# A change to a kernel

A Trainium2 kernel in raw Bass. Each change is traced through the code before it is run; then its result is given, and at the end why.

## The inputs

From the reference program:

~~~python
D_MODEL = 1024
BATCH = 1
SEQ = 1024
DEPTH = 1
N_MIXERS = 4
EPS = 1e-6
CONV_WIDTH = 31
HGRN_EXPAND = 128
HGRN_HEADS = D_MODEL // HGRN_EXPAND
HGRN_CHUNK = 64
POOL_WINDOWS = (2, 4, 8, 16)
POOL_GROUPS = len(POOL_WINDOWS)
POOL_DIM = D_MODEL // POOL_GROUPS
SB_HEADS = 16
SB_HEAD_DIM = D_MODEL // SB_HEADS
SB_BLOCK = 128
MOE_GROUPS = 4
MOE_EXPERTS_PER_GROUP = 8
MOE_EXPERTS = MOE_GROUPS * MOE_EXPERTS_PER_GROUP
MOE_TOP_K = 2
MOE_HIDDEN = D_MODEL // 2
MOE_BLOCK = 128
ATT_HEADS = 8
ATT_KV_HEADS = 2
ATT_HEAD_DIM = 128
ATT_GROUP = ATT_HEADS // ATT_KV_HEADS
ROPE_THETA = 500000.0
ROPE_FRACTION = 4
IDX_HEADS = 4
IDX_DIM = 64
TOPK_MAX = 256
Q_BLOCK = 128
SSM_EXPAND = 2
SSM_D_INNER = SSM_EXPAND * D_MODEL
SSM_HEAD_DIM = 64
SSM_HEADS = SSM_D_INNER // SSM_HEAD_DIM
SSM_GROUPS = 4
SSM_STATE = 128
SSM_CONV = 4
SSM_CHUNK = 128
N_BRANCHES = 2
ATT_Q_DIM = ATT_HEADS * ATT_HEAD_DIM
ATT_KV_DIM = ATT_KV_HEADS * ATT_HEAD_DIM
IDX_ROT_DIM = IDX_DIM // ROPE_FRACTION
def setup_inputs(seed=0):
    out = dict(first_inputs(seed))
    for name, value in second_inputs(seed + 1).items():
        if name != "x":
            out[name + "_2"] = value
    return out
def setup_inputs(seed=0):
    import zlib
    import numpy as np
    out = dict(_drawn_inputs(seed))
    spreads = {}
    factors = {'ada_b': 2.866,
     'norm_mix_g': 4.386,
     'norm_ffn_g': 2.873,
     'conv_b_in': 8.0,
     'conv_b_dw': 7.505,
     'conv_ln_g': 4.34,
     'conv_ln_b': 8.0,
     'moe_b_rg': 8.0,
     'moe_b_re': 8.0,
     'ada_b_2': 8.0,
     'q_norm_g_2': 8.0,
     'k_norm_g_2': 8.0,
     'idx_k_ln_g_2': 8.0,
     'idx_k_ln_b_2': 154.79,
     'conv_b_2': 8.0,
     'd_skip_2': 5.383,
     'ssm_norm_g_2': 3.398}
    for name, (base, spread) in spreads.items():
        noise = np.random.default_rng([zlib.crc32(name.encode()), seed]).standard_normal(out[name].shape)
        drawn = base * np.exp(spread * noise) if base else spread * noise
        out[name] = jnp.asarray(drawn.astype(out[name].dtype))
    for name, factor in factors.items():
        out[name] = (out[name] * factor).astype(out[name].dtype)
    return out
~~~

## The kernel

This version passes the check below. Parts that the changes do not touch are left out, as marked.

~~~python
import numpy as np
from contextlib import ExitStack
import concourse.bass as bass
from concourse import mybir
F32 = mybir.dt.float32
I32 = mybir.dt.int32
U32 = mybir.dt.uint32
BF16 = mybir.dt.bfloat16
F16 = mybir.dt.float16
ALU = mybir.AluOpType
ACT = mybir.ActivationFunctionType
AX = mybir.AxisListType
P = 128
D = 1024
S = 1024
KC = D // P
TT = S // P
HALF = 512
EPS = 1e-6
CONV = 31
GROUPS, PER_GROUP = 4, 8
EXPERTS = GROUPS * PER_GROUP
FFN = D // 2
ROUTE_ROWS = 2 * S // P + EXPERTS
BLOCK = P // 2
SLOT_BLOCKS = 2 * S // BLOCK + EXPERTS
TABLE_ROWS = SLOT_BLOCKS + 1
HEADS, KV_HEADS, HD = 8, 2, 128
IDX_HEADS, IDX_DIM = 4, 64
TOPK = 256
# ... lines 31 to 33 left out
GW = HPG * SSM_HD
# ... lines 35 to 40 left out
EARLY_GATES = 8
EARLY_Z = 2
W_UP = 256.0
# ... lines 44 to 61 left out
    freq = [np.power(500000.0, -(2.0 * np.arange(n // 2) / n)) for n in (HD // 4, IDX_DIM // 4)]
# ... lines 63 to 75 left out
        self.nc, self.ctx, self.ins, self.sems = nc, ctx, ins, []
    def sb(self, name, shape, dtype=F32, ctx=None):
        return (ctx or self.ctx).enter_context(self.nc.sbuf_tensor(name, shape, dtype))
    def ps(self, name, shape, dtype=F32, ctx=None):
        return (ctx or self.ctx).enter_context(self.nc.psum_tensor(name, shape, dtype))
    def sem(self, name):
        self.sems.append(self.nc.alloc_semaphore(name))
        return self.sems[-1]
# ... lines 84 to 89 left out
    def pv(self, name, i=0, n=1):
        at = PV_AT[name] + i
        return self.params[:, at:at + n]
def chain(eng, sem):
    count = [0]
    def step(ins):
        count[0] += 1
        ins.then_inc(sem, 1)
        eng.wait_ge(sem, count[0])
    return step
def product(nc, out, lhsT, rhs, start, stop):
    (lh, ll), (rh, rl) = lhsT, rhs
    nc.tensor.matmul(out, lhsT=lh, rhs=rh, start=start, stop=False)
    nc.tensor.matmul(out, lhsT=lh, rhs=rl, start=False, stop=False)
    return nc.tensor.matmul(out, lhsT=ll, rhs=rh, start=False, stop=stop)
def part(pair, *index):
    return tuple(pair[(slice(None), n, *index)] for n in range(2))
# ... lines 107 to 124 left out
def modulation_products(k, step, w, sums, j, rows=range(KC)):
    for c in rows:
        scale = k.csilu[:, int(j >= 6 * D // HALF), c:c + 1]
# ... lines 128 to 138 left out
        last = k.nc.tensor.matmul(out[:, col:col + 1], lhsT=sums[:, m * P:(m + 1) * P],
                                  rhs=k.const("ones")[:, 0:1], start=True, stop=True)
# ... lines 141 to 147 left out
    nc, ins = k.nc, k.ins
# ... lines 149 to 159 left out
        dve_step = k.sem("mod_dve_step")
# ... lines 161 to 266 left out
def high_part(nc, out, w):
    return nc.scalar.activation(out, w, ACT.Copy, scale=W_UP)
def low_part(nc, out, w, high):
    return nc.vector.scalar_tensor_tensor(out, in0=w, scalar=W_UP, in1=high, op0=ALU.mult, op1=ALU.subtract)
# ... lines 271 to 274 left out
    nc, ins = k.nc, k.ins
    with ExitStack() as ctx:
        w, w_in = k.cw, k.cw_in
        ada_slot = k.late_slot
        ws, high, low = k.cws, k.cws_high, k.cws_low
        b_up, b_ph = k.sb("cb_up", [P, KC], ctx=ctx), k.sb("cb_ph", [P, CG, KC], ctx=ctx)
        u, sig = k.sb("cu", [P, S], ctx=ctx), k.steps[:, :, :, :].rearrange("p n t h -> p (n t h)")[:, 0:S]
# ... lines 282 to 292 left out
        h_high, h_low = k.sem("c_h_high"), k.sem("c_h_low")
        ada_in, ada_used = k.sem("c_ada_in"), k.sem("c_ada_used")
        mm_done, sig_done, u_done, small, dve_step = (k.sem(f"c_{n}") for n in ("mm", "sig", "u", "small", "dve"))
        u_high, u_low, u_stored, y_out, y_stored = (k.sem(f"c_{n}") for n in (
            "u_high", "u_low", "u_stored", "y_out", "y_stored"))
        u_in, y_in = [k.sem(f"c_u_in{i}") for i in range(2)], [k.sem(f"c_y_in{i}") for i in range(2)]
        part_means, shift_sb, centred, squared, summed = (k.sem(f"c_{n}") for n in (
            "part_means", "shift_sb", "centred", "squared", "summed"))
# ... lines 301 to 305 left out
        last = KC - 1
# ... lines 307 to 432 left out
            def split(i):
                act.wait_ge(w_in[i % 2], 32 * (i // 2 + 1))
                if i >= 2:
                    act.wait_ge(mm_done, i - 1)
                high_part(nc, ws[:, 0, i % 2], w[:, i % 2]).then_inc(high, 1)
# ... lines 438 to 476 left out
            def split(i):
                dve.wait_ge(high, i + 1)
                low_part(nc, ws[:, 1, i % 2].rearrange("p a c q -> p (a c q)"),
                         w[:, i % 2].rearrange("p a c q -> p (a c q)"),
                         ws[:, 0, i % 2].rearrange("p a c q -> p (a c q)")).then_inc(low, 1)
# ... lines 482 to 557 left out
    nc, ins, w = k.nc, k.ins, k.next_w
# ... lines 559 to 562 left out
        sb = lambda n, s, d=F32: k.sb(f"f_{n}", s, d, ctx=ctx)
# ... lines 564 to 580 left out
        w_in = [k.sem(f"f_w_in{c}") for c in range(KC)]
        ada_in = [k.sem(f"f_ada_in{i}") for i in range(3)]
        (mean_done, mean_free, centred, squared, sq_used, var_sb, std_done, scaled, activated, h_high, h_low) = (
            k.sem(f"f_{n}") for n in ("mean_done", "mean_free", "centred", "squared", "sq_used", "var_sb", "std_done",
                                      "scaled", "activated", "h_high", "h_low"))
        (gain_ready, bias_mm, gate_mm, gate_sb, high, low, mm_done, gated_done, added) = (
            k.sem(f"f_{n}") for n in ("gain_ready", "bias_mm", "gate_mm", "gate_sb", "high", "low", "mm_done",
                                      "gated_done", "added"))
# ... lines 589 to 593 left out
        k.x_stored = nc.alloc_semaphore("x_stored")
        block = ctx.enter_context(nc.Block())
        y = lambda h, c: k.y[:, c, h * HALF:(h + 1) * HALF]
        hT = lambda n, h, c: k.hT[:, n, c, h * HALF:(h + 1) * HALF]
# ... lines 598 to 923 left out
            def normalise(t):
                act.wait_ge(row_rstd, t + 1)
                if t == 0:
                    act.wait_ge(low, KC)
                    act.wait_ge(ada_used, 2)
                if t >= 4:
                    act.wait_ge(k.normed_stored[t % 4], 16 * (t // 4))
                    act.wait_ge(turned, 2 * (t - 3))
                nc.scalar.activation(normed[:, t % 4, :].rearrange("p (c q) -> p q c", c=KC),
                                     k.x_tok[:, t, :].rearrange("p (q c) -> p q c", c=KC), ACT.Copy, scale=ss[:, t:t + 1]) \
                    .then_inc(normed_ready, 1)
                act.wait_ge(normed_ready, t + 1)
                act.dma_start(k.normed_dram[t * P:(t + 1) * P, :], normed[:, t % 4, :]).then_inc(k.normed_stored[t % 4], 16)
# ... lines 937 to 1004 left out
def router_stage(k):
    nc, ins = k.nc, k.ins
    NL = GROUPS + EXPERTS
    with ExitStack() as ctx:
        sb = lambda n, s, d=F32: k.sb(f"r_{n}", s, d, ctx=ctx)
# ... lines 1010 to 1015 left out
        c1, m1, m2, e2, gp = (sb(n, [P, TT]) for n in ("c1", "m1", "m2", "e2", "gp"))
        cnt, nb, cum, start, one = (sb(n, [P, EXPERTS]) for n in ("cnt", "nb", "cum", "start", "one"))
        dfull = sb("dfull", [P, TT, EXPERTS])
        dest_f, blk, low = sb("dest_f", [P, 2, TT]), sb("blk", [P, 2, TT]), sb("low", [P, 2, TT])
# ... lines 1020 to 1027 left out
        mask_ready, pos_done, hot, tab_done, tables16, dve_step = (k.sem(f"r_{n}") for n in (
            "mask_ready", "pos_done", "hot", "tab_done", "tables16", "dve_step"))
        desc_g, desc_e = rows[:, 0:GROUPS], rows[:, GROUPS:NL]
# ... lines 1031 to 1036 stand in the diff
            load_down(k, sp, 2)
# ... lines 1038 to 1141 left out
            nc.gpsimd.tensor_copy(before16[:, :], k.const("before")).then_inc(tables16, 1)
            nc.gpsimd.tensor_copy(ones16[:, :], k.const("ones")).then_inc(tables16, 1)
WEIGHT_SLOTS = 3
UNIT = KC * FFN
# ... lines 1146 to 1157 left out
def alloc_expert_weights(k):
# ... lines 1159 to 1162 left out
    k.g_in, k.u_in, k.d_in = ([k.nc.alloc_semaphore(f"m_{n}_in{i}") for i in range(WEIGHT_SLOTS)] for n in ("g", "u", "d"))
# ... lines 1164 to 1172 left out
def experts_stage(k):
# ... lines 1174 to 1176 left out
    with ExitStack() as ctx:
        sb = lambda n, s, d=F32: k.sb(f"m_{n}", s, d, ctx=ctx)
# ... lines 1179 to 1186 left out
        x_in, idx_ready, xt_done, xt_sb, gu_done, sg_done, hid_done, ht_done, ht_sb, y_done, y_read, y_stored = (
# ... lines 1188 to 1193 stand in the diff
        def end(eng, e):
            return eng.value_load(k.block_end[0:1, e:e + 1], min_val=e + 1, max_val=SLOT_BLOCKS)
# ... lines 1196 to 1248 left out
        def _(pe):
# ... lines 1250 to 1288 left out
            for e in range(EXPERTS):
                behind = end(pe, e)
                pe.wait_ge(k.g_in[e % WEIGHT_SLOTS], 16 * (e // WEIGHT_SLOTS + 1))
# ... lines 1292 to 1298 left out
                first = behind
# ... lines 1300 to 1305 stand in the diff
                    nc.scalar.activation(sg[:, i, :], gu_ps[i][g_rows, 0:FFN // 2], ACT.Silu).then_inc(sg_done, 1)
# ... lines 1307 to 1310 left out
                act.wait_ge(y_read, n + 2)
# ... lines 1312 to 1322 stand in the diff
                dve.wait_ge(xt_done, n + 1)
                for c in range(KC):
# ... lines 1325 to 1330 stand in the diff
                for i in range(2):
# ... lines 1332 to 1336 left out
                dve.wait_ge(y_stored, 32 * n + 32)
                nc.vector.tensor_tensor(y[:, :], y_ps[:, :], k.gate_half[:, :], ALU.mult).then_inc(y_read, 1)
def alloc_routing(k, ctx):
    k.dest = k.sb("dest", [P, 2, TT], U32, ctx=ctx)
    k.row_gain, k.row_gain_in, k.row_gain_out = (k.sb("row_gain", [P, 2, KC], ctx=ctx), k.nc.alloc_semaphore("row_gain_in"),
                                                 k.nc.alloc_semaphore("row_gain_out"))
# ... lines 1343 to 1346 left out
    k.block_end = k.sb("block_end", [P, EXPERTS], I32, ctx=ctx)
# ... lines 1348 to 1361 left out
ROPE_A, ROPE_I = HD // 4 // 2, IDX_DIM // 4 // 2
# ... lines 1363 to 1370 left out
def tokens_stage(k):
    nc, ins = k.nc, k.ins
    with ExitStack() as ctx:
        sb = lambda n, s, d=F32: k.sb(f"q_{n}", s, d, ctx=ctx)
# ... lines 1375 to 1378 left out
        final = cells(k, rest_at + KC * rest, D)
# ... lines 1380 to 1384 left out
        full = cells(k, 3 * S, S).rearrange("p (c q) -> p c q", c=KC)
        row0, row1 = sb("row0", [P, 2, D]), sb("row1", [P, D])
        stat, rstd = sb("stat", [P, 2, 2]), sb("rstd", [P, 2, 2])
        sums = sb("sums", [P, 2, 2])
# ... lines 1389 to 1399 stand in the diff
            .rearrange("p (a b d) -> p a b d", a=2, b=2)
# ... lines 1401 to 1415 stand in the diff
        gain, shift = k.gain[:, 2 * KC:3 * KC], k.mod[:, 6 * KC:7 * KC]
        bank_of = lambda n: (n // 4 + 2) % 4
# ... lines 1418 to 1425 stand in the diff
            sp.dma_start(lnr[:, 0, :], ins["idx_ln_g"].partition_broadcast(P)).then_inc(small_in, 16)
            sp.dma_start(lnr[:, 1, :], ins["idx_ln_b"].partition_broadcast(P)).then_inc(small_in, 16)
# ... lines 1428 to 1433 stand in the diff
        def _(pe):
            def turn(t):
# ... lines 1436 to 1438 left out
                if t >= 4:
                    pe.wait_ge(tr_out, 4 * (t - 3))
# ... lines 1441 to 1444 left out
            def transposes(t):
                pe.wait_ge(ready, t + 1)
                if t:
                    pe.wait_ge(tr_out, 4 * t)
# ... lines 1449 to 1470 left out
            for c in range(KC):
                pe.wait_ge(high, c + 1)
# ... lines 1473 to 1478 left out
            for t in range(1, TT):
                tile_in(t)
                for n in range(4):
                    if n == 3 and t + 2 < TT:
                        turn(t + 2)
                    pe.wait_ge(raw_done, 5 * (t - 1) + evac[n])
# ... lines 1485 to 1490 stand in the diff
            def split(c):
                act.wait_ge(k.tok_in[c], 16)
                w = token_weights(k, c)
                high_part(nc, w_q[:, 0, c, :], w[:, 0:S])
                high_part(nc, w_rest[:, 0, c, :], w[:, S:TOKEN_COLS]).then_inc(high, 1)
            def squares(t):
                act.wait_ge(summed, t + 1)
                nc.scalar.activation(row1[:, :], k.x_tok[:, t, :], ACT.Square,
                                     accum_out=sums[:, t % 2, 0:1]).then_inc(x_squared, 1)
            def weighed_squares(t):
                act.wait_ge(weighed, t + 1)
                act.wait_ge(x_squared, t + 1)
                nc.scalar.activation(row1[:, :], row0[:, t % 2], ACT.Square,
                                     accum_out=sums[:, t % 2, 1:2]).then_inc(w_squared, 1)
            def roots(t):
                act.wait_ge(var2, t + 1)
                nc.scalar.activation(stat[:, t % 2], stat[:, t % 2], ACT.Sqrt).then_inc(std2, 1)
            def residual(t):
                act.wait_ge(normed, t + 1)
                nc.scalar.activation(row0[:, t % 2], row0[:, t % 2], ACT.Copy,
                                     scale=rstd[:, t % 2, 0:1]).then_inc(second, 1)
# ... lines 1512 to 1523 left out
            def evacuate(t, n):
                a, b = spans[n]
                act.wait_ge(mm_done, 4 * t + n + 1)
                if n == 2:
                    nc.scalar.activation(raw[:, t % 2, a:a + 256], mm[n][:, 0:256], ACT.Copy,
                                         scale=1.0 / W_UP).then_inc(raw_done, 1)
                    nc.scalar.activation(k.v_tok[:, t, :], mm[n][:, 256:512], ACT.Copy,
                                         scale=1.0 / W_UP).then_inc(raw_done, 1)
                    return
                at = a if n < 2 else a - V_COLS
                nc.scalar.activation(raw[:, t % 2, at:at + b - a], mm[n][:, 0:b - a], ACT.Copy,
                                     scale=1.0 / W_UP).then_inc(raw_done, 1)
            def out(t):
                span = slice(t * P, (t + 1) * P)
                for n in range(4):
                    act.wait_ge(tr_done, 4 * t + n + 1)
# ... lines 1540 to 1545 left out
                    else:
# ... lines 1547 to 1564 stand in the diff
            split(6)
            roots(1)
            residual(1)
            split(7)
            high_tokens(1)
            squares(2)
# ... lines 1571 to 1584 stand in the diff
                nc.scalar.activation(ss[:, t % 2], ss[:, t % 2], ACT.Sqrt).then_inc(std, 1)
                act.wait_ge(inverse, t + 1)
                for h in range(QK_HEADS):
# ... lines 1588 to 1603 stand in the diff
                if t >= 2:
                    pool.wait_ge(x_stored[t % 2], 16 * (t // 2))
                nc.gpsimd.indirect_dma_start(
                    out=row0[:, t % 2, :], out_offset=None, in_=k.slot_out,
                    in_offset=bass.IndirectOffsetOnAxis(ap=k.dest_nat[:, 0, t:t + 1], axis=0)).then_inc(row0_in[t % 2], 16)
            def fetch1(t):
                if t:
                    pool.wait_ge(w_squared, t)
                nc.gpsimd.indirect_dma_start(
                    out=row1[:, :], out_offset=None, in_=k.slot_out,
                    in_offset=bass.IndirectOffsetOnAxis(ap=k.dest_nat[:, 1, t:t + 1], axis=0)).then_inc(row1_in, 16)
            def weigh(t):
                pool.wait_ge(summed, t + 1)
# ... lines 1617 to 1624 stand in the diff
                qk = raw[:, t % 2, 0:QK_COLS]
                pool.wait_ge(raw_done, 5 * t + 3)
# ... lines 1627 to 1652 stand in the diff
            v = nc.vector
            def split(c):
                dve.wait_ge(high, c + 1)
                w = token_weights(k, c)
                low_part(nc, w_q[:, 1, c, :], w[:, 0:S], w_q[:, 0, c, :])
                low_part(nc, w_rest[:, 1, c, :], w[:, S:TOKEN_COLS], w_rest[:, 0, c, :]).then_inc(low, 1)
            def add_rows(t):
                x = k.x_tok[:, t, :]
                if t == 0:
                    dve.wait_ge(k.x_natural, 16)
                    dve.wait_ge(k.nat_in, 64)
                dve.wait_ge(row0_in[t % 2], 16 * (t // 2 + 1))
                step(v.scalar_tensor_tensor(x, in0=row0[:, t % 2], scalar=k.gates_nat[:, 0, t:t + 1], in1=x,
                                            op0=ALU.mult, op1=ALU.add))
# ... lines 1667 to 1672 stand in the diff
                step(v.tensor_scalar(stat[:, s], sums[:, s], 1.0 / D, None, ALU.mult))
                step(v.tensor_scalar(stat[:, s, 0:1], stat[:, s, 0:1], EPS, None, ALU.add))
                v.scalar_tensor_tensor(stat[:, s, 1:2], in0=stat[:, s, 0:1], scalar=EPS, in1=stat[:, s, 1:2],
                                       op0=ALU.mult, op1=ALU.add).then_inc(var2, 1)
            def normalise(t):
                s = t % 2
                dve.wait_ge(std2, t + 1)
# ... lines 1680 to 1706 stand in the diff
                x1, x2 = x[:, :, 0:half], x[:, :, half:2 * half]
# ... lines 1708 to 1710 left out
                v.tensor_tensor(c, x2, cs, ALU.mult)
# ... lines 1712 to 1725 stand in the diff
            normalise(1)
            split(5)
            split(6)
            split(7)
# ... lines 1730 to 1745 stand in the diff
                v.tensor_copy(k.dt_raw[:, t, :], r[:, QK_COLS + 324:QK_COLS + 356])
# ... lines 1747 to 1751 left out
                step(v.tensor_scalar(ss[:, s, 10:11], ss[:, s, 10:11], 1.0 / IDX_DIM, EPS, ALU.mult, ALU.add))
# ... lines 1753 to 1760 stand in the diff
# ... lines 1761 to 1763 left out
                rope(kc_[:, s].unsqueeze(1), 1, ROPE_I, ROPE_A, t)
                rope(qi, IDX_HEADS, ROPE_I, ROPE_A, t)
# ... lines 1766 to 1773 stand in the diff
                                           gq[:, n, :].unsqueeze(1).to_broadcast([P, b - a, HD]), ALU.mult)
                    step(last)
                rope(heads, QK_HEADS, ROPE_A, 0, t)
                dve.sem_inc(ready, 1)
# ... lines 1778 to 1780 left out
def select_stage(k):
    nc, ins = k.nc, k.ins
    first = TOPK // P
    with ExitStack() as ctx:
        sb = lambda n, s, d=F32: k.sb(f"s_{n}", s, d, ctx=ctx)
# ... lines 1786 to 1788 left out
        scaled = k.sem("s_scaled")
        high, low = k.sem("s_high"), k.sem("s_low")
        blocks = list(range(first, TT))
# ... lines 1792 to 1796 left out
        sig = [cells(k, 3 * S, S), sb("sig", [P, S])[:, :]]
        junk = [x.bitcast(BF16)[:, n * S:(n + 1) * S] for x in (ties, rank) for n in range(2)]
        found, cand, kept = (sb(n, [P, len(blocks)], I32) for n in ("found", "cand", "kept"))
        count, room = sb("count", [P, len(blocks)]), sb("room", [P, len(blocks)])
# ... lines 1801 to 1803 left out
# ... lines 1804 to 1812 stand in the diff
        share = [range(i - 1, i) if i else () for i in range(len(blocks) - 1)] + [range(len(blocks) - 2, n_jobs)]
        block = ctx.enter_context(nc.Block())
        @block.sync
        def _(sp):
# ... lines 1817 to 1829 stand in the diff
# ... lines 1830 to 1841 left out
            def job(j, a):
                if a == 0:
                    pe.wait_ge(high, j + 1)
# ... lines 1845 to 1861 left out
        def _(act):
            def split(j):
                act.wait_ge(w_in[j % 2], 16 * (j // 2 + 1))
                high_part(nc, w[:, j % 2], w[:, j % 2]).then_inc(scaled, 1)
                if j >= 2:
                    act.wait_ge(pj_done, j - 1)
                act.wait_ge(scaled, j + 1)
                nc.scalar.copy(ws[:, 0, j % 2], w[:, j % 2]).then_inc(high, 1)
            split(0)
            for i, b in enumerate(blocks):
                n, _ = causal(b)
                for h in range(IDX_HEADS):
# ... lines 1874 to 1879 left out
                    dst = work[:, work_at[i]:work_at[i + 1]] if h == 0 else rl[:, m % 2, 0:n]
                    nc.scalar.activation(dst, rl[:, m % 2, 0:n], ACT.Copy,
                                         scale=k.widx[:, b, h:h + 1]).then_inc(relu_sb, 1)
                for j in share[i]:
# ... lines 1884 to 1892 stand in the diff
                        act.wait_ge(*((part_low, n - 1) if n >= 2 else (used, len(blocks) * (IDX_HEADS - 1))))
                        nc.scalar.copy(k.parts[n][:, 0, :], k.whole[n]).then_inc(part_high, 1)
        @block.gpsimd
        def _(pool):
            nc.gpsimd.tensor_scalar(future[:, :], k.const("before"), -BIG, None, ALU.mult).then_inc(fut, 1)
            pool.wait_ge(fut, 1)
            def split(j):
                pool.wait_ge(high, j + 1)
                for c in range(0, KC, 2):
                    last = nc.gpsimd.tensor_tensor(ws[:, 1, j % 2, c:c + 2], w[:, j % 2, c:c + 2], ws[:, 0, j % 2, c:c + 2],
                                                   ALU.subtract)
                last.then_inc(low, 1)
# ... lines 1905 to 1974 left out
    ready = k.x_tok[:, 4, :].bitcast(F16).rearrange("p (b c q) -> p b c q", b=2, c=KC)
# ... lines 1976 to 1978 left out
    scale = float(HD ** -0.5)
    lag, shared, slots = 4, HEADS // KV_HEADS, 4
    with ExitStack() as ctx:
        sb = lambda n, s, d=F32: k.sb(f"a_{n}", s, d, ctx=ctx)
# ... lines 1983 to 1994 left out
        n_jobs = len(groups) * shared
# ... lines 1996 to 2000 left out
        w_raw, w_in, ready = branch_first(k)
# ... lines 2002 to 2129 left out
    nc, ins = k.nc, k.ins
# ... lines 2131 to 2140 left out
        g_in, late_used, late_mm = (k.sem(f"ba_{n}") for n in ("g_in", "late_used", "late_mm"))
        late_in = [k.sem(f"ba_late_in{n}") for n in range(2)]
        acc = [k.ps(f"ba_ps{i}", [P, S], ctx=ctx) for i in range(2)]
        w_in = [k.sem(f"ba_w_in{i}") for i in range(2)]
        done, out, high, low, o_high, o_low = (k.sem(f"ba_{n}") for n in ("done", "out", "high", "low", "o_high", "o_low"))
# ... lines 2146 to 2149 left out
        r_in, a_done, absx, exped, plus, logged, adt_ready, summed, expsum, dve_step = (k.sem(f"d_{n}") for n in (
            "r_in", "a_done", "absx", "exped", "plus", "logged", "adt_ready", "summed", "expsum", "dve_step"))
# ... lines 2152 to 2201 left out
            def split(j):
                act.wait_ge(w_in[j % 2], 16 * ((j + 1) // 2))
                if j >= 3:
                    act.wait_ge(done, j - 1)
                high_part(nc, ws[:, 0, j % 2], w[:, j % 2]).then_inc(high, 1)
# ... lines 2207 to 2249 left out
            def split(j):
                dve.wait_ge(high, j)
                low_part(nc, ws[:, 1, j % 2].rearrange("p c q -> p (c q)"), w[:, j % 2].rearrange("p c q -> p (c q)"),
                         ws[:, 0, j % 2].rearrange("p c q -> p (c q)")).then_inc(low, 1)
# ... lines 2254 to 2295 left out
    last = 8 * D + 16
# ... lines 2297 to 2316 left out
    nc, ins = k.nc, k.ins
# ... lines 2318 to 2320 left out
        sb = lambda n, s, d=F32: k.sb(f"i{g}_{n}", s, d, ctx=ctx)
# ... lines 2322 to 2328 left out
        w_in = [k.sem(f"i{g}_w_in{i}") for i in range(2)]
        pads, pj_done, u_done, conv, act_done, tr_done, tr_out, dve_step, high, low = (
            k.sem(f"i{g}_{n}") for n in ("pads", "pj_done", "u_done", "conv", "act_done", "tr_done",
                                        "tr_out", "dve_step", "high", "low"))
# ... lines 2333 to 2359 left out
                nc.gpsimd.tensor_copy(k.after16, k.const("after")).then_inc(parts, 1)
# ... lines 2361 to 2419 left out
            def split(j):
                dve.wait_ge(high, splits(j))
                low_part(nc, ws[j % 2][:, 1].rearrange("p c q -> p (c q)"), raw(j).rearrange("p c q -> p (c q)"),
                         ws[j % 2][:, 0].rearrange("p c q -> p (c q)")).then_inc(low, 1)
# ... lines 2424 to 2453 left out
            def split(j):
                if j:
                    act.wait_ge(w_in[j % 2], 16 * ((j + 1) // 2))
                elif g == 0:
                    act.wait_ge(first_in, 16)
                if j >= 2:
                    act.wait_ge(pj_done, j - 1)
                high_part(nc, ws[j % 2][:, 0], raw(j)).then_inc(high, 1)
# ... lines 2462 to 2502 left out
    nc, ins = k.nc, k.ins
    heads = slice(g * HPG, (g + 1) * HPG)
    with ExitStack() as ctx:
        sb = lambda n, s, d=F32: k.sb(f"y{g}_{n}", s, d, ctx=ctx)
# ... lines 2507 to 2526 left out
        before = lambda j: max((i for i in range(j) if bank_of[i] == bank_of[j]), default=None)
# ... lines 2528 to 2764 left out
    nc, ins = k.nc, k.ins
# ... lines 2766 to 2768 left out
        sig, att = k.mg_sig, k.mg_att
# ... lines 2770 to 2775 left out
        w_in = [k.sem(f"mg_w_in{c}") for c in range(KC)]
        x_in, stored, last_added = k.sem("mg_x_in"), k.sem("mg_stored"), k.sem("mg_last_added")
        cols = lambda h: slice(h * HALF, (h + 1) * HALF)
        high, low, mul, summed, m_high, m_low = (k.sem(f"mg_{n}") for n in (
            "high", "low", "mul", "summed", "m_high", "m_low"))
        gate_mm, gate_sb, mm_done, gated_done, added = (k.sem(f"mg_{n}") for n in (
            "gate_mm", "gate_sb", "mm", "gated_done", "added"))
# ... lines 2783 to 2853 left out
            def split(c):
                dve.wait_ge(high, c + 1)
                low_part(nc, ws[:, 1, c, :], weight(c), ws[:, 0, c, :]).then_inc(low, 1)
# ... lines 2857 to 2898 left out
def mixer_program(nc, ins, out):
    with ExitStack() as ctx:
# ... lines 2901 to 2915 left out
        with ExitStack() as first:
# ... lines 2917 to 2919 left out
            with ExitStack() as means:
# ... lines 2921 to 2939 left out
                route = ExitStack()
# ... lines 2941 to 2949 stand in the diff
            k.v_tok = cells(k, UNIT + 2 * S, 2 * S).rearrange("p (t d) -> p t d", t=TT)
            k.qidxT, k.kidxT = cells(k, 0, 2 * S).rearrange("p (a s) -> p a s", a=2), cells(k, 2 * S, S)
            k.qT = k.x_tok[:, :, :].rearrange("p t (h q) -> p t h q", q=P)
            spare = 2 * UNIT + sum(P * (b + 1) for b in range(TOPK // P, TT))
            k.whole = [k.x_tok[:, t, :] for t in range(TT)] + [k.kT[:, a, :] for a in range(KV_HEADS)] + \
                [k.v_tok[:, 4 * n:4 * n + 4, :].rearrange("p t d -> p (t d)") for n in range(2)]
# ... lines 2956 to 2961 stand in the diff
# ... lines 2962 to 2965 left out
def second_block(k, out):
    ctx = k.ctx
    k.clear_semaphores()
    with ExitStack() as s:
        k.y_ssm = k.sb("y_ssm", [P, KC, S], ctx=s)
        k.mg_sig, k.mg_att = (halves_of_hT(k, n).rearrange("p (a s) -> p a s", a=4) for n in range(2))
        k.mg_sig_in, k.mg_att_in = ([k.nc.alloc_semaphore(f"mg_{n}_in{i}") for i in range(4)] for n in ("sig", "att"))
        k.mg_first_in = k.nc.alloc_semaphore("mg_first_in")
# ... lines 2974 to 3031 left out
~~~

## The check

Each version is built for the chip and then run in the instruction-level simulator with its race detector on. The run must end, and the outputs must be finite and agree with the reference within bounds. A version can fail by a data race, a semaphore race, a deadlock, NaN or inf, wrong values, a read of memory that it has not written, or a refusal by the build. The simulator fills memory that was never written with NaN and refuses most reads of bytes that still belong to an earlier tile. The race detector takes semaphore waits and drains, with what follows from them, as order. Queue order serves between TensorE's matmuls and transposes, except in the row-tile case below; on another engine it does not order a compute instruction's write after an earlier compute instruction's read, whatever the distance. It also counts as data races, when nothing orders them, two engines on one PSUM bank and 32-partition quadrant, reads included; two matmuls from different row tiles of one tiling mode into one bank and quadrant; and two Pool instructions in which different Q7 cores both read or both write the same 16 partitions, the cores being counted from each operand's start partition. A wait on an engine's compute instruction covers its earlier compute instructions. Most reads of SBUF or PSUM bytes last written under another tensor's name are refused, padding included.

## Change 1, to the kernel above

~~~diff
--- before.py
+++ after.py
@@ -1031,6 +1031,8 @@
         block = ctx.enter_context(nc.Block())
         @block.sync
         def _(sp):
+            sp.dma_start(k.pos_i[:, :], ins["positions"]).then_inc(k.pos_in, 16)
+            sp.dma_start(k.freq[:, :], ins["freq"].partition_broadcast(P)).then_inc(k.pos_in, 16)
             for n in range(4):
                 sp.wait_ge(k.normed_stored[n], 16 * TT // 4)
             load_up(k, sp, 1)
@@ -1188,6 +1190,7 @@
             k.sem(f"m_{n}") for n in ("x_in", "idx_ready", "xt_done", "xt_sb", "gu_done", "sg_done", "hid_done",
                                       "ht_done", "ht_sb", "y_done", "y_read", "y_stored"))
         turn = k.sem("m_turn")
+        k.y_stored, k.turn = y_stored, turn
         order_out = k.sem("m_order_out")
         g_rows, u_rows = slice(BLOCK, P), slice(0, BLOCK)
         block = ctx.enter_context(nc.Block())
@@ -1300,6 +1303,9 @@
         @block.scalar
         def _(act):
             blocks = end(act, EXPERTS - 1)
+            act.wait_ge(k.ang_ready, 1)
+            nc.scalar.activation(k.sin[:, :, :], k.sin[:, :, :], ACT.Sin)
+            nc.scalar.activation(k.cos[:, :, :], k.cos[:, :, :], ACT.Sin)
             with act.Fori(0, blocks) as n:
                 for i in range(2):
                     act.wait_ge(gu_done, 4 * n + 2 * i + 2)
@@ -1312,11 +1318,10 @@
                 for half in range(2):
                     act.dma_start(k.slot_out[bass.ds(n * BLOCK, BLOCK), half * HALF:(half + 1) * HALF],
                                   y[half * BLOCK:(half + 1) * BLOCK, :]).then_inc(y_stored, 16)
-            act.wait_ge(y_stored, 32 * blocks + 32)
-            act.sem_inc(turn, 1)
         @block.vector
         def _(dve):
             blocks = end(dve, EXPERTS - 1)
+            step = chain(dve, k.sem("m_dve_step"))
             dve.sem_inc(y_read, 1)
             dve.sem_inc(y_stored, 32)
             def turned(n):
@@ -1325,6 +1330,29 @@
                     last = nc.vector.tensor_scalar(xT[:, c, :], xt_ps[:, c, :], gain[:, c:c + 1], shift[:, c:c + 1],
                                                    ALU.mult, ALU.add)
                 last.then_inc(xt_sb, 1)
+            def angles():
+                nf = ROPE_A + ROPE_I
+                dve.wait_ge(k.pos_in, 32)
+                step(nc.vector.tensor_copy(k.pos[:, :], k.pos_i[:, :]))
+                step(nc.vector.tensor_tensor(k.ang[:, :, :], k.pos[:, :].unsqueeze(2).to_broadcast([P, TT, nf]),
+                                     k.freq[:, :].unsqueeze(1).to_broadcast([P, TT, nf]), ALU.mult))
+                step(nc.vector.tensor_scalar(k.cos[:, :, :], k.ang[:, :, :], float(1 / (2 * np.pi)), None, ALU.mult))
+                step(nc.vector.tensor_scalar(k.cos[:, :, :], k.cos[:, :, :], 12582912.0, None, ALU.add))
+                step(nc.vector.tensor_scalar(k.cos[:, :, :], k.cos[:, :, :], -12582912.0, None, ALU.add))
+                c1 = 6.28125
+                c2 = float(np.float32(np.round((2 * np.pi - c1) * 2 ** 21) / 2 ** 21))
+                for part in (c1, c2, 2 * np.pi - c1 - c2):
+                    step(nc.vector.scalar_tensor_tensor(k.ang[:, :, :].rearrange("p t f -> p (t f)"),
+                                                in0=k.cos[:, :, :].rearrange("p t f -> p (t f)"), scalar=float(-part),
+                                                in1=k.ang[:, :, :].rearrange("p t f -> p (t f)"),
+                                                op0=ALU.mult, op1=ALU.add))
+                step(nc.vector.tensor_scalar(k.sin[:, :, :], k.ang[:, :, :], 3.1415925, -3.1415925, ALU.min, ALU.max))
+                step(nc.vector.scalar_tensor_tensor(k.cos[:, :, :].rearrange("p t f -> p (t f)"),
+                                            in0=k.sin[:, :, :].rearrange("p t f -> p (t f)"), scalar=-1.0,
+                                            in1=k.sin[:, :, :].rearrange("p t f -> p (t f)"), op0=ALU.mult, op1=ALU.max))
+                nc.vector.tensor_scalar(k.cos[:, :, :], k.cos[:, :, :], -1.0, float(np.pi / 2), ALU.mult, ALU.add) \
+                    .then_inc(k.ang_ready, 1)
+            angles()
             dve.wait_ge(k.row_gain_in, 32)
             turned(0)
             with dve.Fori(0, blocks) as n:
@@ -1389,11 +1417,7 @@
         sq = k.steps[:, :, :, :].rearrange("p n t h -> p (n t h)")
         gq = k.gate_half[:, 0:2 * HD].rearrange("p (a d) -> p a d", a=2)
         lnr = k.gate_half[:, 2 * HD:2 * HD + 2 * IDX_DIM].rearrange("p (a d) -> p a d", a=2)
-        pos_i, pos = sb("pos_i", [P, TT], I32), sb("pos", [P, TT])
-        nf = ROPE_A + ROPE_I
-        freq, ang = sb("freq", [P, nf]), sb("ang", [P, TT, nf])
-        sin, cos = sb("sin", [P, TT, nf]), sb("cos", [P, TT, nf])
-        turns = cos
+        sin, cos = k.sin, k.cos
         ss, mu = sb("ss", [P, 2, QK_HEADS + 1]), sb("mu", [P, 2])
         kc_, ksq = sb("kc", [P, 2, IDX_DIM]), sb("ksq", [P, IDX_DIM])
         kd = k.router_w[:, :, :].rearrange("p c n -> p (c n)")[:, 0:4 * IDX_DIM] \
@@ -1401,15 +1425,18 @@
         mm = [k.ps(f"q_mm{i}", [P, HALF], ctx=ctx) for i in range(4)]
         tp = k.ps("q_tp", [P, 4, HALF], ctx=ctx)
         high, low = k.sem("q_high"), k.sem("q_low")
-        pos_in, small_in, mm_done, raw_done, tr_done, tr_out = (k.sem(f"q_{n}") for n in (
-            "pos_in", "small_in", "mm_done", "raw_done", "tr_done", "tr_out"))
-        sq_done, var, std, scaled, inverse, ready, ang_ready, trig, dve_step = (k.sem(f"q_{n}") for n in (
-            "sq_done", "var", "std", "scaled", "inverse", "ready", "ang_ready", "trig", "dve_step"))
+        small_in, mm_done, raw_done, tr_done, tr_out = (k.sem(f"q_{n}") for n in (
+            "small_in", "mm_done", "raw_done", "tr_done", "tr_out"))
+        sq_done, var, std, scaled, inverse, ready, dve_step = (k.sem(f"q_{n}") for n in (
+            "sq_done", "var", "std", "scaled", "inverse", "ready", "dve_step"))
         row0_in, row1_in = [k.sem(f"q_row0_in{n}") for n in range(2)], k.sem("q_row1_in")
         final_in, summed, x_squared, weighed, w_squared = (k.sem(f"q_{n}") for n in (
             "final_in", "summed", "x_squared", "weighed", "w_squared"))
         var2, std2, rstd2, normed, second = (k.sem(f"q_{n}") for n in ("var2", "std2", "rstd2", "normed", "second"))
         x_stored = [k.sem(f"q_x_stored{n}") for n in range(2)]
+        g_in, g_high, g_low, g_done = (k.sem(f"q_gate_{n}") for n in ("in", "high", "low", "done"))
+        w_gate, ws_gate = row1[:, :].rearrange("p (c q) -> p c q", c=KC), \
+            row0[:, 0].bitcast(F16).rearrange("p (b c q) -> p b c q", b=2, c=KC)
         h_turned, h_full, h_high, h_low = (k.sem(f"q_h_{n}") for n in ("turned", "full", "high", "low"))
         spans = [(0, 512), (512, 1024), (1024, 1536), (1536, TOKEN_COLS)]
         evac = (1, 2, 4, 5)
@@ -1418,8 +1445,6 @@
         block = ctx.enter_context(nc.Block())
         @block.sync
         def _(sp):
-            sp.dma_start(pos_i[:, :], ins["positions"]).then_inc(pos_in, 16)
-            sp.dma_start(freq[:, :], ins["freq"].partition_broadcast(P)).then_inc(pos_in, 16)
             sp.dma_start(final, ins["final_g"].partition_broadcast(P)).then_inc(final_in, 16)
             sp.dma_start(gq[:, 0, :], ins["q_norm_g"].partition_broadcast(P)).then_inc(small_in, 16)
             sp.dma_start(gq[:, 1, :], ins["k_norm_g"].partition_broadcast(P)).then_inc(small_in, 16)
@@ -1428,6 +1453,8 @@
             for t in range(TT):
                 sp.wait_ge(second, t + 1)
                 sp.dma_start(k.x_dram[t * P:(t + 1) * P, :], row0[:, t % 2]).then_inc(x_stored[t % 2], 16)
+            sp.wait_ge(w_squared, TT)
+            sp.dma_start(w_gate, ins["w_gates"][0]).then_inc(g_in, 16)
             for n in range(2):
                 sp.wait_ge(x_stored[n], 16 * TT // 2)
         @block.tensor
@@ -1485,6 +1512,14 @@
                     for c in range(KC):
                         span_product(t, n, c)
                 transposes(t - 1)
+            pe.wait_ge(g_high, 1)
+            pe.wait_ge(g_low, 1)
+            pe.wait_ge(raw_done, 5 * (TT - 1) + 2)
+            for a in range(0, S, HALF):
+                for c in range(KC):
+                    last = product(nc, mm[a // HALF][:, :], part(ws_gate, c), part(k.hT, c, slice(a, a + HALF)),
+                                   c == 0, c == KC - 1)
+                last.then_inc(g_done, 1)
             transposes(TT - 1)
         @block.scalar
         def _(act):
@@ -1547,18 +1582,15 @@
                         last = nc.scalar.copy(k.kidxT[:, span], src[:, 0, :])
                     last.then_inc(tr_out, 1)
             split(0)
-            act.wait_ge(ang_ready, 1)
-            nc.scalar.activation(sin[:, :, :], sin[:, :, :], ACT.Sin)
-            nc.scalar.activation(cos[:, :, :], cos[:, :, :], ACT.Sin).then_inc(trig, 1)
             split(1)
             split(2)
             squares(0)
-            split(3)
             weighed_squares(0)
             roots(0)
-            residual(0)
+            split(3)
             split(4)
             high_tokens(0)
+            residual(0)
             split(5)
             squares(1)
             weighed_squares(1)
@@ -1571,14 +1603,18 @@
             weighed_squares(2)
             roots(2)
             residual(2)
+            squares(3)
+            weighed_squares(3)
+            roots(3)
+            residual(3)
             act.wait_ge(low, KC)
             for n in range(4):
                 evacuate(0, n)
             high_tokens(2)
             for t in range(TT):
-                if t + 3 < TT:
-                    squares(t + 3)
-                    weighed_squares(t + 3)
+                if t + 4 < TT:
+                    squares(t + 4)
+                    weighed_squares(t + 4)
                 if t:
                     out(t - 1)
                 act.wait_ge(var, t + 1)
@@ -1588,16 +1624,23 @@
                     x = raw[:, t % 2, h * HD:(h + 1) * HD]
                     last = nc.scalar.activation(x, x, ACT.Copy, scale=ss[:, t % 2, h:h + 1])
                 last.then_inc(scaled, 1)
-                if t + 3 < TT:
-                    roots(t + 3)
-                    residual(t + 3)
+                if t + 4 < TT:
+                    roots(t + 4)
+                    residual(t + 4)
                 if t + 1 < TT:
                     for n in range(3):
                         evacuate(t + 1, n)
                     if t + 3 < TT:
                         high_tokens(t + 3)
                     evacuate(t + 1, 3)
+                if t == TT - 3:
+                    act.wait_ge(g_in, 16)
+                    act.wait_ge(x_stored[0], 16 * TT // 2)
+                    high_part(nc, ws_gate[:, 0], w_gate).then_inc(g_high, 1)
             out(TT - 1)
+            act.wait_ge(g_done, 2)
+            for a in range(0, S, HALF):
+                nc.scalar.activation(k.z_att[:, 0, a:a + HALF], mm[a // HALF][:, :], ACT.Silu, scale=1.0 / W_UP)
         @block.gpsimd
         def _(pool):
             def fetch0(t):
@@ -1617,8 +1660,7 @@
                 nc.gpsimd.tensor_tensor(row0[:, t % 2], k.x_tok[:, t, :], final, ALU.mult).then_inc(weighed, 1)
             def low_tokens(t):
                 pool.wait_ge(h_high, t + 1)
-                if t == 0:
-                    pool.wait_ge(low, 4)
+                pool.wait_ge(h_low, t)
                 nc.gpsimd.tensor_tensor(k.hT[:, 1, :, t * P:(t + 1) * P], full, k.hT[:, 0, :, t * P:(t + 1) * P],
                                         ALU.subtract).then_inc(h_low, 1)
             def heads(t):
@@ -1627,26 +1669,32 @@
                 if t:
                     pool.wait_ge(var, t)
                 nc.gpsimd.tensor_tensor(sq[:, :], qk, qk, ALU.mult).then_inc(sq_done, 1)
+            blocks = pool.value_load(k.block_end[0:1, EXPERTS - 1:EXPERTS], min_val=EXPERTS, max_val=SLOT_BLOCKS)
             pool.wait_ge(k.nat_in, 64)
+            pool.wait_ge(k.y_stored, 32 * blocks + 32)
+            pool.sem_inc(k.turn, 1)
             fetch0(0)
             fetch1(0)
             fetch0(1)
             pool.wait_ge(final_in, 16)
-            for t in range(3):
-                weigh(t)
+            pool.wait_ge(weighed, 1)
+            for t in range(4):
+                if t:
+                    weigh(t)
                 fetch1(t + 1)
-                low_tokens(t)
+                if t in (1, 3):
+                    low_tokens(t if t == 1 else 2)
                 fetch0(t + 2)
             for t in range(TT):
-                if t + 3 < TT:
-                    weigh(t + 3)
                 if t + 4 < TT:
-                    fetch1(t + 4)
+                    weigh(t + 4)
+                if t + 5 < TT:
+                    fetch1(t + 5)
                 heads(t)
                 if t + 3 < TT:
                     low_tokens(t + 3)
-                if t + 5 < TT:
-                    fetch0(t + 5)
+                if t + 6 < TT:
+                    fetch0(t + 6)
         @block.vector
         def _(dve):
             step = chain(dve, dve_step)
@@ -1667,6 +1715,14 @@
                 dve.wait_ge(row1_in, 16 * (t + 1))
                 v.scalar_tensor_tensor(x, in0=row1[:, :], scalar=k.gates_nat[:, 1, t:t + 1], in1=x,
                                        op0=ALU.mult, op1=ALU.add).then_inc(summed, 1)
+            def first_weigh():
+                dve.wait_ge(summed, 1)
+                dve.wait_ge(final_in, 16)
+                v.tensor_tensor(row0[:, 0], k.x_tok[:, 0, :], final, ALU.mult).then_inc(weighed, 1)
+            def first_low():
+                dve.wait_ge(h_high, 1)
+                dve.wait_ge(low, 4)
+                v.tensor_tensor(k.hT[:, 1, :, 0:P], full, k.hT[:, 0, :, 0:P], ALU.subtract).then_inc(h_low, 1)
             def variances(t):
                 s = t % 2
                 dve.wait_ge(w_squared, t + 1)
@@ -1680,27 +1736,6 @@
                 v.reciprocal(rstd[:, s], stat[:, s]).then_inc(rstd2, 1)
                 dve.wait_ge(rstd2, t + 1)
                 v.tensor_scalar(k.x_tok[:, t, :], row0[:, s], rstd[:, s, 1:2], None, ALU.mult).then_inc(normed, 1)
-            def angles():
-                dve.wait_ge(pos_in, 32)
-                step(v.tensor_copy(pos[:, :], pos_i[:, :]))
-                step(v.tensor_tensor(ang[:, :, :], pos[:, :].unsqueeze(2).to_broadcast([P, TT, nf]),
-                                     freq[:, :].unsqueeze(1).to_broadcast([P, TT, nf]), ALU.mult))
-                step(v.tensor_scalar(turns[:, :, :], ang[:, :, :], float(1 / (2 * np.pi)), None, ALU.mult))
-                step(v.tensor_scalar(turns[:, :, :], turns[:, :, :], 12582912.0, None, ALU.add))
-                step(v.tensor_scalar(turns[:, :, :], turns[:, :, :], -12582912.0, None, ALU.add))
-                c1 = 6.28125
-                c2 = float(np.float32(np.round((2 * np.pi - c1) * 2 ** 21) / 2 ** 21))
-                for part in (c1, c2, 2 * np.pi - c1 - c2):
-                    step(v.scalar_tensor_tensor(ang[:, :, :].rearrange("p t f -> p (t f)"),
-                                                in0=turns[:, :, :].rearrange("p t f -> p (t f)"), scalar=float(-part),
-                                                in1=ang[:, :, :].rearrange("p t f -> p (t f)"),
-                                                op0=ALU.mult, op1=ALU.add))
-                step(v.tensor_scalar(sin[:, :, :], ang[:, :, :], 3.1415925, -3.1415925, ALU.min, ALU.max))
-                step(v.scalar_tensor_tensor(cos[:, :, :].rearrange("p t f -> p (t f)"),
-                                            in0=sin[:, :, :].rearrange("p t f -> p (t f)"), scalar=-1.0,
-                                            in1=sin[:, :, :].rearrange("p t f -> p (t f)"), op0=ALU.mult, op1=ALU.max))
-                v.tensor_scalar(cos[:, :, :], cos[:, :, :], -1.0, float(np.pi / 2), ALU.mult, ALU.add) \
-                    .then_inc(ang_ready, 1)
             def rope(x, heads, half, at, t):
                 cs = cos[:, t, at:at + half].unsqueeze(1).to_broadcast([P, heads, half])
                 sn = sin[:, t, at:at + half].unsqueeze(1).to_broadcast([P, heads, half])
@@ -1712,14 +1747,15 @@
                 step(v.tensor_tensor(d, x1, sn, ALU.mult))
                 v.tensor_tensor(x1, a, b, ALU.subtract)
                 step(v.tensor_tensor(x2, c, d, ALU.add))
-            angles()
             split(0)
+            split(1)
             add_rows(0)
-            split(1)
+            first_weigh()
             variances(0)
             normalise(0)
             split(2)
             split(3)
+            first_low()
             add_rows(1)
             split(4)
             variances(1)
@@ -1730,16 +1766,22 @@
             add_rows(2)
             variances(2)
             normalise(2)
+            add_rows(3)
+            variances(3)
+            normalise(3)
             dve.wait_ge(small_in, 64)
-            dve.wait_ge(trig, 1)
             for t in range(TT):
                 s = t % 2
                 r = raw[:, s, :]
                 heads = r[:, 0:QK_COLS].rearrange("p (h d) -> p h d", d=HD)
                 qi = r[:, QK_COLS:QK_COLS + 256].rearrange("p (h d) -> p h d", d=IDX_DIM)
                 ki = r[:, QK_COLS + 256:QK_COLS + 320]
-                if t + 3 < TT:
-                    add_rows(t + 3)
+                if t + 4 < TT:
+                    add_rows(t + 4)
+                if t == TT - 2:
+                    dve.wait_ge(g_high, 1)
+                    low_part(nc, ws_gate[:, 1].rearrange("p c q -> p (c q)"), w_gate.rearrange("p c q -> p (c q)"),
+                             ws_gate[:, 0].rearrange("p c q -> p (c q)")).then_inc(g_low, 1)
                 dve.wait_ge(raw_done, 5 * t + 5)
                 step(v.tensor_scalar(k.widx[:, t, :], r[:, QK_COLS + 320:QK_COLS + 324],
                                      float(IDX_HEADS ** -0.5 * IDX_DIM ** -0.5), None, ALU.mult))
@@ -1753,8 +1795,8 @@
                 dve.wait_ge(sq_done, t + 1)
                 step(v.tensor_reduce(ss[:, s, 0:10], sq[:, :].rearrange("p (h d) -> p h d", d=HD), AX.X, ALU.add))
                 v.tensor_scalar(ss[:, s, 0:10], ss[:, s, 0:10], 1.0 / HD, EPS, ALU.mult, ALU.add).then_inc(var, 1)
-                if t + 3 < TT:
-                    variances(t + 3)
+                if t + 4 < TT:
+                    variances(t + 4)
                 dve.wait_ge(std, t + 1)
                 v.reciprocal(ss[:, s], ss[:, s]).then_inc(inverse, 1)
                 dve.wait_ge(inverse, t + 1)
@@ -1766,8 +1808,8 @@
                 if t >= 2:
                     dve.wait_ge(tr_done, 4 * (t - 1))
                 step(v.tensor_copy(kd[:, s], kc_[:, s].unsqueeze(1).to_broadcast([P, 2, IDX_DIM])))
-                if t + 3 < TT:
-                    normalise(t + 3)
+                if t + 4 < TT:
+                    normalise(t + 4)
                 dve.wait_ge(scaled, t + 1)
                 for n, (a, b) in enumerate(((0, HEADS), (HEADS, QK_HEADS))):
                     last = v.tensor_tensor(heads[:, a:b, :], heads[:, a:b, :],
@@ -1804,9 +1846,9 @@
         w_in = [k.sem(f"s_w_in{i}") for i in range(2)]
         pj_done, pj_out, sc_done, relu, used, scored, counted, fut, dve_step = (k.sem(f"s_{n}") for n in (
             "pj_done", "pj_out", "sc_done", "relu", "used", "scored", "counted", "fut", "dve_step"))
-        n_jobs = 2 * KC + EARLY_GATES
+        n_jobs, early = 2 * KC + EARLY_GATES - 1, KC - 1
         stored, relu_sb = [k.sem(f"s_stored{n}") for n in range(2)], k.sem("s_relu_sb")
-        k.gates_stored, k.gates_stores = stored, 16 * (n_jobs - KC) // 2
+        k.gates_stored, k.gates_stores = stored, 16 * (n_jobs - early) // 2
         part_high, part_low = k.sem("s_part_high"), k.sem("s_part_low")
         first_part = len(blocks)
         groups = [range(0, 2), range(2, 6)]
@@ -1817,13 +1859,13 @@
             for j in range(n_jobs):
                 if j >= 2:
                     sp.wait_ge(low, j - 1)
-                sp.dma_start(w[:, j % 2], ins["w_gates"][j]).then_inc(w_in[j % 2], 16)
-                if j >= KC + 2:
+                sp.dma_start(w[:, j % 2], ins["w_gates"][j + 1]).then_inc(w_in[j % 2], 16)
+                if j >= early + 2:
                     sp.wait_ge(pj_out, j - 1)
-                    sp.dma_start(k.gates_dram[j - KC - 2], sig[j % 2]).then_inc(stored[j % 2], 16)
+                    sp.dma_start(k.gates_dram[j - early - 2], sig[j % 2]).then_inc(stored[j % 2], 16)
             for j in range(n_jobs, n_jobs + 2):
                 sp.wait_ge(pj_out, j - 1)
-                sp.dma_start(k.gates_dram[j - KC - 2], sig[j % 2]).then_inc(stored[j % 2], 16)
+                sp.dma_start(k.gates_dram[j - early - 2], sig[j % 2]).then_inc(stored[j % 2], 16)
         @block.tensor
         def _(pe):
             def scores(i, b, pair):
@@ -1884,9 +1926,9 @@
                     if j + 1 < n_jobs:
                         split(j + 1)
                     act.wait_ge(pj_done, j + 1)
-                    if j >= KC + 2:
-                        act.wait_ge(stored[j % 2], 16 * ((j - KC) // 2))
-                    dst, func = (k.z_att[:, j, :], ACT.Silu) if j < KC else (sig[j % 2], ACT.Sigmoid)
+                    if j >= early + 2:
+                        act.wait_ge(stored[j % 2], 16 * ((j - early) // 2))
+                    dst, func = (k.z_att[:, j + 1, :], ACT.Silu) if j < early else (sig[j % 2], ACT.Sigmoid)
                     nc.scalar.activation(dst, pj_ps[j % 2][:, :], func, scale=1.0 / W_UP).then_inc(pj_out, 1)
                     n = j - first_part
                     if 0 <= n < len(k.whole):
@@ -2941,9 +2983,16 @@
                 k.logits = k.sb("logits", [P, TT, GROUPS + EXPERTS], ctx=route)
                 front_stage(k)
             k.clear_semaphores()
+            nf = ROPE_A + ROPE_I
+            spare = k.steps[:, :, :, :].rearrange("p n t h -> p (n t h)")
+            by_tile = lambda x: x.rearrange("p (t f) -> p t f", t=TT)
+            k.ang, k.freq, k.pos = by_tile(spare[:, 0:TT * nf]), spare[:, TT * nf:(TT + 1) * nf], spare[:, HALF:HALF + TT]
+            k.pos_i = spare[:, HALF + TT:HALF + 2 * TT].bitcast(I32)
+            k.sin = by_tile(k.pv("conv_w_dw", 0, TT * nf))
+            k.cos = by_tile(k.logits[:, :, :].rearrange("p t n -> p (t n)")[:, 0:TT * nf])
+            k.pos_in, k.ang_ready = nc.alloc_semaphore("pos_in"), nc.alloc_semaphore("ang_ready")
             k.nat_in, k.tok_in = k.sem("nat_in"), [k.sem(f"tok_in{c}") for c in range(KC)]
             router_stage(k)
-            route.close()
             experts_stage(k)
             k.z_att = arena_units(k, 4, 2).rearrange("p (c s) -> p c s", c=KC)
             k.kT = cells(k, UNIT, 2 * S).rearrange("p (a s) -> p a s", a=KV_HEADS)
@@ -2956,6 +3005,7 @@
             k.parts = [x.bitcast(F16).rearrange("p (a n) -> p a n", a=2)
                        for x in [cells(k, spare + n * S, S) for n in range(2)] + k.whole[:-2]]
             tokens_stage(k)
+            route.close()
             k.clear_semaphores()
             with ExitStack() as att:
                 k.bias = k.sb("bias", [P, TT * (TT + 1) // 2 * P], BF16, ctx=att)
~~~

### Trace

Step 1. Inventory, in diff order.
- Router sync: loads `k.pos_i` and `k.freq`; `k.pos_in` += 32.
- Experts: exports `y_stored` and `turn`. ACT waits `k.ang_ready`, runs Sin on `k.sin` and `k.cos`, and loses its final `y_stored` wait and `turn` increment. DVE gains `m_dve_step` and `angles()`.
- Tokens: local trig buffers removed; `g_*` semaphores, `w_gate` (row1) and `ws_gate` (row0 slot 0) added.
- Tokens sync: gate weight DMA. PE: 48 gate matmuls into mm[0] and mm[1]. ACT: reordered prologue, lookahead 4, gate high part, Silu into `k.z_att[:, 0]`.
- Tokens Pool: `y_stored` wait, new fetch order. DVE: first weigh and first low taken over, lookahead 4, gate low part.
- Select: `n_jobs` 23, `early` 7, weight index j+1.
- Mixer: views in steps, params and logits; `route.close()` later.

Step 2. Do the borrowed bytes fit and stay alive? nf = 16 + 8 = 24, TT*nf = 192. The steps tile holds at least QK_COLS = 1280 floats, since `sq[:, :]` pairs with `qk`. ang is 0..191, freq 192..215, pos 512..519, pos_i 520..527: disjoint. Sin takes 192 of the 31*8 = 248 depthwise columns, cos 192 of 8*36 = 288 logits. `k.cos` is first written in the experts block, after the router has used logits. `route.close()` follows `tokens_stage`, so logits lives through `rope`. The name `spare` becomes an integer later, but the views exist already. Whether the router touches steps is in omitted lines; printed code later uses that tile as scratch only.

Step 3. Are the angle writes ordered? `dve.wait_ge(k.pos_in, 32)` takes both full DMA counts. Each DVE operation goes through `step`; the last increments `k.ang_ready`, and ACT waits for 1. The Sins have no increment, and their reader is in the next block. In experts no printed line uses steps, sin or cos otherwise. `part` is local to `angles`, so the global `part` used by PE stays intact.

Step 4. Can slot_out be read early, or m_y be overwritten under its last store? Pool waits `32 * blocks + 32`: 32 from DVE plus 32 per block, the exact total. It precedes `fetch0(0)`. Row0 and row1 are first written by those fetches, and x additions depend on them. The writes that can precede are splits, `final` (cells) and gate_half; gate_half's experts reader was a DVE instruction of the finished block. The placement of `w_q` and y is omitted. No printed early write is shown to hit y.

Step 5. Does someone in experts wait on `turn`? The printed lines show increments only; lines 1196 to 1248 are omitted. A waiter there would now hang, but none is printed.

Step 6. Prologue by hand. ACT: splits 0, 1, 2, squares(0). DVE: splits 0, 1, add_rows(0), first_weigh. `dve.wait_ge(summed, 1)` covers both earlier x and row0 accesses, so the in-place WAR is closed. weighed = 1 lets ACT square, variances(0) and roots(0) follow, then normalise(0). DVE splits 2 and 3 need high 4; ACT gives split(3) after roots(0). `first_low` needs h_high 1; ACT reaches high_tokens(0) after split(4), with no printed need of DVE beyond low 4. residual(0) then frees row0 slot 0 for fetch0(2).

Step 7. Mixed incrementers: can a wait be met by the wrong one? `weighed` is raised by DVE first; Pool passes `pool.wait_ge(weighed, 1)` before its own first. `h_low` is raised by DVE first; Pool's low_tokens(t) waits `h_low` t. Both sequences are total orders.

Step 8. Pool trips. t=0: fetch1(1), w_squared 1; fetch0(2), x_stored[0] 16. t=1: weigh(1), fetch1(2), low(1) with h_high 2, fetch0(3). ACT's high_tokens(1) follows residual(1) and split(7), which need none of these later fetches. t=2: weigh(2), fetch1(3), fetch0(4) with x_stored[0] 32 from residual(2). t=3: weigh(3), fetch1(4), low(2) with h_high 3. ACT gets there after tile 3's norms and evacuate(0); tile 3 had its rows from t=1 and t=2. Would ACT's squares(3) want Pool's low(2)? No: weigh(3) comes before low(2).

Step 9. Main trips. t=0: DVE add_rows(4) uses fetches already issued; Pool weigh(4), fetch1(5) after w_squared 5, heads(0); ACT squares(4), roots(4), residual(4), evacuate(1), high(3); then Pool low(3), fetch0(6) at x_stored[0] 48. t=1: fetch0(7) at x_stored[1] 48. t=3: tile 7 is weighed, squared and normalised. At t=4 all t+4 guards end. A slot of stat or rstd is reused two tiles later: roots(t+2) follows residual(t) on ACT, and DVE's reciprocal waits std2, so rstd is free.

Step 10. Gate weights. Sync's store loop ends at second 8, at ACT t=3, so the DMA can finish before ACT waits `g_in` at t = 5. w_squared 8 covers ACT's last row1 write, and that followed `summed` 8, DVE's last row1 read. Slot 0 of row0: four stores, x_stored[0] = 64 = 16*8//2. 2*8*128 F16 elements equal 1024 floats. DVE at t=6 waits g_high 1, inheriting the store wait. ACT raises it before its t=6 trip, so no cycle arises.

Step 11. Gate matmuls. PE waits raw_done 37 = 35 + 2: tile 7's spans 0 and 1 have left mm[0] and mm[1]; spans 2 and 3 sit in other banks. Shapes 128x128 by 128x512, F16, one bank each. PE waits g_high and g_low. transposes(6) needs ready 7 from DVE t=6, whose gate low part needs only g_high. g_done reaches 2, and ACT reads after `out(TT - 1)`, which PE feeds after the gate product. Does z_att[0] overwrite live weights? If w_rest lay there, every product with it precedes g_done on PE's queue, and weigh(7) had read `final` long before. Clean.

Step 12. Select. z_att[1..7] come from j = 0..6 with w_gates[1..7]. Gates j = 7..22 use w_gates[8..23] and go to gates_dram[0..15]. ACT j=9 waits stored[1] 16, j=10 stored[0] 16, j=11 stored[1] 32: right. Each parity stores 8 times, 128 = 16*16//2. Parts need j = 6..17, under 23. W_UP scaling matches the old z path.

Step 13. Space and semaphores. Tokens drops 32+32+96+768+768+768 = 2464 bytes and keeps logits, 1152 bytes. Experts carries logits longer, beside buffers that are partly omitted; the total cannot be formed. Four more semaphores are live; their total is not visible.

Step 14. Weighing. No fault follows from printed lines. The riskiest new access is `ws_gate` over row0 slot 0, closed by `act.wait_ge(x_stored[0], 16 * TT // 2)`; the late slot_out fetch is closed by the moved `y_stored` wait. What remains is an omitted `turn` waiter, an early write over y, or space. A pass is forecast.

Verdict before the run: it passes the check (chance of passing: 73 in 100).

### Result

The version passed the check. It also gave the right result on a Trainium2 chip.

## Why change 1 passed

A near version deadlocked:

~~~text
DeadlockException: Deadlock detected!
simulate(): machine quiescent with 45 timeline(s) still parked — deadlock:
  core 0 I-10001: parked on SemWait { wait: SyncWait { sync_type: semaphore, id: 189, ant_name: Some("q_h_high"), wait_mode: sem_ge_imm, wait_value: Some(3), wait_reg: None }, receive_overhead_ns: 8 }
  core 0 I-10168: parked on SemWait { wait: SyncWait { sync_type: semaphore, id: 166, ant_name: Some("q_w_squared"), wait_mode: sem_ge_imm, wait_value: Some(4), wait_reg: None }, receive_overhead_ns: 7 }
[cut]
~~~

From that version to this one:

~~~diff
--- before.py
+++ after.py
@@ -1683,6 +1683,6 @@
                     weigh(t)
                 fetch1(t + 1)
-                if 0 < t < 3:
-                    low_tokens(t)
+                if t in (1, 3):
+                    low_tokens(t if t == 1 else 2)
                 fetch0(t + 2)
             for t in range(TT):
~~~

The tokens stage could most easily have broken in the Pool prologue. ACT now runs `squares(3)`, `weighed_squares(3)`, `roots(3)` and `residual(3)` before `high_tokens(2)`. `weighed_squares(3)` waits for `weighed` 4, which only Pool's `weigh(3)` gives. `low_tokens(2)` waits for `h_high` 3, which only `high_tokens(2)` gives. Pool must therefore issue `weigh(3)` first. The lines `if t in (1, 3):` and `low_tokens(t if t == 1 else 2)` do that: trip 3 runs `weigh(3)`, `fetch1(4)`, then `low_tokens(2)`.

The near version used `if 0 < t < 3:`, which put `low_tokens(2)` in trip 2, before `weigh(3)`. Pool waits for ACT and ACT waits for Pool. The message shows a wait on `q_h_high` 3, which is Pool's. The one on `q_w_squared` 4 is likely DVE's `variances(3)`, since Pool would reach its own wait for that value only in `fetch1(4)`. ACT's wait on `weighed` is likely among the cut lines.

The deciding rule comes from the code: a queue parked on a wait issues nothing behind it, so an increment must not stand behind a wait that depends on it. The message confirms the park. The passing version also gave the right result on the chip; the near version was not run there.

The trace in hindsight. The forecast was right. Step 8 decided it: it ran Pool's trips against ACT's order and closed this cycle with "weigh(3) comes before low(2)". The recounts agree: 48 gate matmuls, `raw_done` 37, `g_done` 2, `n_jobs` 23, 128 per store parity, 2464 bytes dropped against 1152 kept. Steps 2, 4, 5, 6, 11 and 13 leaned on left-out lines: the router's use of steps, the placement of `w_q` and y, a waiter on `turn`, the body of `high_tokens`, where `z_att` lies, and the space and semaphore totals. The pass settles that none of these breaks the check, and the chip run agrees on the result.

To carry over. When a lookahead is deepened on one engine of a stage, run the prologue of every engine trip by trip and check that no queue waits for a signal whose producer needs an instruction standing behind that same wait.
